# A change to a kernel

A Trainium2 kernel in Tile. Each change is traced through the code before it is run; then its result is given, and at the end why.

## The inputs

From the reference program:

~~~python
D_MODEL = 2048
BATCH = 1
SEQ = 256
DEPTH = 1
HEAD_DIM = 64
N_HEADS_TOTAL = D_MODEL // HEAD_DIM
MIX_WIDTH = N_HEADS_TOTAL * HEAD_DIM
N_NSA_HEADS = N_HEADS_TOTAL // 2
N_FOX_HEADS = N_HEADS_TOTAL - N_NSA_HEADS
NSA_GQA = 4
N_NSA_KV = N_NSA_HEADS // NSA_GQA
CMP_BLOCK = 32
CMP_STRIDE = 16
CMP_HIDDEN = 2 * HEAD_DIM
SLC_BLOCK = 64
SLC_TOP_N = 16
WINDOW = 512
Q_BLOCK = 128
SLC_Q_BLOCK = 64
REL_BUCKETS = 32
REL_MAX_DIST = 128
N_GROUPS = 4
EXPERTS_PER_GROUP = 8
N_EXPERTS = N_GROUPS * EXPERTS_PER_GROUP
EXPERT_TOP_K = 2
EXPERT_FF = D_MODEL // 4
NORM_EPS = 1e-6
NEG_INF = -1e30
FORCE_BONUS = 1e4
NSA_Q_COLS = N_NSA_HEADS * HEAD_DIM
NSA_KV_COLS = N_NSA_KV * HEAD_DIM
NSA_GATE_COLS = N_NSA_HEADS * 3
FOX_COLS = N_FOX_HEADS * HEAD_DIM
IN_SPLIT_SIZES = (NSA_Q_COLS,) + (NSA_KV_COLS,) * 6 + (NSA_GATE_COLS, FOX_COLS, FOX_COLS, FOX_COLS, N_FOX_HEADS)
IN_COLS = sum(IN_SPLIT_SIZES)
kernel_name = 'hybrid_nsa_fox_hmoe'
~~~

The reference program's inputs, by name, type and shape:

~~~text
x: float32 [1, 256, 2048]
attn_norm_w: float32 [1, 2048]
w_in: float32 [1, 2048, 5696]
cmp_pe_k: float32 [1, 32, 64]
cmp_pe_v: float32 [1, 32, 64]
cmp_k_w1: float32 [1, 2048, 128]
cmp_k_w2: float32 [1, 128, 64]
cmp_v_w1: float32 [1, 2048, 128]
cmp_v_w2: float32 [1, 128, 64]
rel_bias_table: float32 [32, 16]
fox_forget_b: float32 [1, 16]
nsa_out_norm_w: float32 [1, 1024]
fox_out_norm_w: float32 [1, 1024]
w_out: float32 [1, 2048, 2048]
ffn_norm_w: float32 [1, 2048]
router_group_w: float32 [1, 2048, 4]
router_group_b: float32 [1, 4]
router_expert_w: float32 [1, 2048, 32]
router_expert_b: float32 [1, 32]
expert_w_gate: float32 [1, 32, 2048, 512]
expert_w_up: float32 [1, 32, 2048, 512]
expert_w_down: float32 [1, 32, 512, 2048]
final_norm_w: float32 [2048]
~~~

## The kernel

This version passes the check below. Parts that the changes do not touch are left out, as marked.

~~~python
import math
from collections import deque
from contextlib import ExitStack
import numpy as np
import concourse.bass as bass
import concourse.tile as tile
from concourse import mybir
from concourse._compat import with_exitstack
F32 = mybir.dt.float32
F32R = mybir.dt.float32r
I32 = mybir.dt.int32
BF16 = mybir.dt.bfloat16
# ... lines 13 to 15 left out
PSUM = bass.MemoryType.PSUM
DRAM = bass.MemoryType.DRAM
P = 128
T = 256
D = 2048
# ... lines 21 to 24 left out
CAP = 64
# ... lines 26 to 37 left out
K_ID, K_IO, K_KEEP = 0, 128, 192
# ... lines 39 to 64 left out
def tile_kernel(ctx: ExitStack, tc: tile.TileContext, a: dict, out):
# ... lines 66 to 69 left out
    big = ctx.enter_context(tc.tile_pool(name="big", bufs=1, reuse_waits="tile"))
# ... lines 71 to 76 left out
    def bank(name, tag="b"):
        if tag == "o":
            return psa.tile([P, 512], F32, tag="o", name=name, bufs=1)
        return (psb if tag == "b" else psa).tile([P, 512], F32, tag=tag, name=name)
# ... lines 81 to 84 left out
    with tc.using_default_side("right"):
        fp = rt_st.enter_context(tc.tile_pool(name="fp", bufs=1))
        wk = rt_st.enter_context(tc.tile_pool(name="wk", bufs=2))
        ap_q = rt_st.enter_context(tc.tile_pool(name="ap_q", bufs=2))
    def m8(tag, name, shape, dt=F32):
        return big.tile([P, *shape], dt, tag=tag, name=name)
    def mm(o, l, r, start, stop):
        pe.matmul(o, l, r, start=start, stop=stop, skip_group_check=True)
    xs = [big.tile([P, D], F32, tag=f"s{t}", name=f"xs{t}") for t in range(2)]
# ... lines 94 to 103 left out
    ident = cst[:, K_ID:K_ID + P]
# ... lines 105 to 126 left out
    def stream_dma(i, part=None):
        if i >= len(items):
            return
        nm, src, _, _, jump = items[i]
        if not part:
            raws[i] = big.tile([P, 4, 512], F32, tag=f"r{i % 3}", name=f"raw_{nm}")
        dst, src = raws[i], src.rearrange("(k p) n -> p k n", p=P)
# ... lines 134 to 140 left out
    def stream_conv(h):
# ... lines 142 to 146 left out
        hi, lo = cv[:, 0], cv[:, 1]
# ... lines 148 to 152 left out
    units = deque()
# ... lines 154 to 181 left out
    def run_items(lo_i, hi_i, after=None):
        for i in range(lo_i, hi_i):
            _, _, chunk, post, _ = items[i]
            stream_dma(i + DMA_AHEAD)
            for kk in range(4):
# ... lines 187 to 189 left out
                hi, lo = halves[h]
                chunk(kk, hi[:, kk % 2, :], lo[:, kk % 2, :])
                background()
            if post is not None:
                post()
            if after is not None:
# ... lines 196 to 201 left out
    oraw = [m8(f"o{i}", f"oraw{i}", (8, T)) for i in range(2)]
# ... lines 203 to 205 left out
    rsb = fp.tile([P, T], F32, name="rsb")
    def square(t, n):
        ns = slice(n * 1024, (n + 1) * 1024)
        act.activation(oraw[0][:, 0:4, :].rearrange("p a b -> p (a b)"), xs[t][:, ns], AF.Square,
                       accum_out=ssx[:, t, n:n + 1])
    def x_rstd():
        dve.tensor_tensor(sx, ssx[:, :, 0], ssx[:, :, 1], ALU.add)
        rstd_of(rsx, sx, D, "vx")
    def x_rows():
        for t in range(2):
            dve.tensor_scalar(oraw[0][:, 4, t * P:(t + 1) * P], ident, rsx[:, t:t + 1], None, ALU.mult)
        yield
        yield
        brs = bank("brs", "s")
        mm(brs[:, :T], onesq, oraw[0][:, 4, :], True, True)
        act.copy(rsb, brs[:, :T])
    vec = cp.tile([P, 64], F32, name="vec")
    pv = bank("pv", "s")
    pe.transpose(pv[:, :64], vec_in[0:64, :], ident[:64, :64])
    act.copy(vec, pv[:, :64])
    w_attn, w_nsa, w_fox, pek, pev = vec[:, 0:16], vec[:, 16:24], vec[:, 24:32], vec[:, 32:48], vec[:, 48:64]
    def x_chunk(k):
        b = bank(f"xt{k}", "s")
        for t in range(2):
            pe.transpose(b[:, t * P:(t + 1) * P], xs[t][:, k * P:(k + 1) * P], ident)
        act.activation(xh(k), b[:, :T], AF.Copy, scale=w_attn[:, k:k + 1])
        dve.scalar_tensor_tensor(xl(k), b[:, :T], w_attn[:, k:k + 1], xh(k).bitcast(F32),
                                 ALU.mult, ALU.subtract)
    def t_mm(ps, col0, k, hi, lo, first):
        st = first and k == 0
        cs = slice(col0, col0 + P)
        mm(ps, hi[:, cs], xh(k), st, False)
        mm(ps, hi[:, cs], xl(k), False, False)
        mm(ps, lo[:, cs], xh(k), False, k == 15)
    def n_mm(ps, t, col0, n, k, hi, lo, first):
        st = first and k == 0
        tk = slice(t * P, (t + 1) * P)
        cs = slice(col0, col0 + n)
        mm(ps, xh(k)[:, tk], hi[:, cs], st, False)
        mm(ps, xh(k)[:, tk], lo[:, cs], False, False)
        mm(ps, xl(k)[:, tk], hi[:, cs], False, k == 15)
    def project(col, kind, name, post, jump=0):
        b = []
        def chunk(kg, kk, hi, lo):
            k = kg * 4 + kk
            if not b:
                b.extend(bank(f"{name}_ps{i}") for i in range(2))
            if kind == "T":
                for ct in range(4):
                    t_mm(b[ct // 2][:, (ct % 2) * T:(ct % 2) * T + T], ct * P, k, hi, lo, ct % 2 == 0)
            else:
                for ct in range(2):
                    t_mm(b[0][:, ct * T:ct * T + T], ct * P, k, hi, lo, ct == 0)
                for t in range(2):
                    n_mm(b[1][:, t * 256:t * 256 + 256], t, 256, 256, k, hi, lo, t == 0)
        for kg in range(4):
            items.append((f"{name}{kg}", w_in[kg * 512:(kg + 1) * 512, col:col + jump + (256 if jump else 512)],
                          lambda kk, hi, lo, kg=kg: chunk(kg, kk, hi, lo),
                          (lambda: post(b)) if kg == 3 else None, jump))
    kc2 = []
    def row_scale(dst, src, f=None, s0=0):
        n, c, w = src.shape
        r = rsb[0:n, s0:s0 + w].unsqueeze(1).broadcast_to([n, c, w])
        if f is None:
            dve.tensor_tensor(dst, src, r, ALU.mult)
# ... lines 271 to 278 stand in the diff
    def evac_kcv(b):
        yield from x_rows()
        yield
        act.activation(w64h, w64, AF.Copy)
        dve.tensor_tensor(w64l, w64, w64h.bitcast(F32), ALU.subtract)
        yield
        for i in range(2):
            kt = kc2[i]
            for gp in range(2):
                src = b[i][64 * gp:64 * gp + 64, :].rearrange("p (c t) -> p c t", c=2)
                row_scale(kt[0:64, gp::2, :], src)
                row_scale(kt[64:128, gp::2, 0:T - 1], src[:, :, 1:T], s0=1)
                yield
    gate = fp.tile([P, 2, 48], F32, name="gate")
    nc_dr = drp.tile([16, T], F32, name="nc_dr")
    rv_dr = drp.tile([16, 384], F32, name="rv_dr")
    fbb = fp.tile([P, 16], F32, name="fbb")
    oh = fp.tile([P, OHW], F32, name="oh")
    tab = fp.tile([P, 64], F32, name="tab")
    pool.memset(tab, 0.0)
    cb = fp.tile([P, 2, 8, 2, 16], F32, name="cb")
    w2 = fp.tile([P, 2, 2, 64], F32, name="w2")
# ... lines 301 to 312 left out
    def w1_loads():
        for i, nm in enumerate("kv"):
            w1 = oraw[i].rearrange("p a b -> p (a b)").rearrange("p (l h) -> p l h", l=16)
            sp.dma_start(w1, a[f"cmp_{nm}_w1"].rearrange("(l q) h -> q l h", q=P))
            w1s.append(w1)
# ... lines 318 to 320 left out
    def gates():
        w1_loads()
        bgt = bank("bgt", "o")
# ... lines 324 to 332 left out
        bg = bank("bg", "o")
        for t in range(2):
            pe.transpose(bg[:, t * 64:t * 64 + 64], gt[:, t * P:(t + 1) * P], ident[:64, :64])
        gf = vec_in.rearrange("p (t c) -> p t c", t=2)
        for t in range(2):
            dve.tensor_scalar(gf[:, t, :], bg[:, t * 64:t * 64 + 64], rsx[:, t:t + 1], None, ALU.mult)
        act.activation(gate, gf[:, :, 0:48], AF.Exp, scale=-1.0)
        z = fp.tile([P, 2, 16], F32, name="z")
        nz = fp.tile([P, 2, 16], F32, name="nz")
        for t in range(2):
            dve.tensor_tensor(z[:, t, :], gf[:, t, 48:64], fbb, ALU.add)
        dve.tensor_scalar(nz, z, -1.0, None, ALU.mult)
        dve.tensor_tensor(z, z, nz, ALU.min)
        act.activation(z, z, AF.Exp)
        act.activation(z, z, AF.Ln, bias=1.0)
        dve.tensor_scalar(gate, gate, 1.0, None, ALU.add)
        dve.reciprocal(gate, gate)
        dve.tensor_scalar(nz, nz, 0.0, None, ALU.max)
        dve.tensor_tensor(nz, nz, z, ALU.add)
        yield
        brv = bank("brv", "s")
        mm(brv[:16, 0:384], tab[0:32, 0:16], oh[0:32, 272 - 127:272 - 127 + 384], True, True)
        rv = gmem[0:16, 1280:1664]
        act.copy(rv[:, P:], brv[:16, P:384])
# ... lines 357 to 360 left out
        bc = bank("bc", "s")
# ... lines 362 to 366 left out
        act.copy(ncs, bc[:16, :T])
# ... lines 368 to 372 left out
        for t in range(2):
            bcb = bank(f"bcb{t}", "s")
# ... lines 375 to 377 left out
            for h in range(2):
                dve.tensor_tensor(cb[:, t, :, h, 0:NBLK],
                                  bcb[:, 0:T].rearrange("p (c r h) -> p h r c", c=16, h=2)[:, h, :, 0:NBLK],
                                  const(K_BM + 16 * t, NBLK).unsqueeze(1).broadcast_to([P, 8, NBLK]),
                                  ALU.add)
            yield
    kcd = fp.tile([P, 4, 2, 16], F32, name="kcd")
    pool.memset(kcd, 0.0)
    vcbd = []
    t_ = m8("m4", "scaled", (2, 4, 256))
    scaled, vcm = t_[:, 0], t_[:, 1].rearrange("p a b -> p (a b)").rearrange("p (g j c) -> p g j c", g=2, j=4)
    def compress():
        bks = []
        bkm = m8("m3", "bk", (2, 16, 64))
        for i, pv_ in enumerate((pek, pev)):
# ... lines 393 to 395 left out
            for g in range(4):
                src = bass.AP(tensor=kc2[i].tensor, offset=kc2[i].offset + g * T,
                              ap=[kc2[i].ap[0], [2, 16], [16, NBLK]])
                pool.tensor_tensor(bkg[:, :, g, 0:NBLK], src, pv_.unsqueeze(2).broadcast_to([P, 16, NBLK]), ALU.add)
            bks.append(bk)
        bh = bank("bhc", "s")
# ... lines 402 to 406 left out
        sg = wk.tile([P, P], F32, tag="pr", name="sg", bufs=4)
        act.activation(sg, bh[:, :P], AF.Exp, scale=-1.0)
        yield
        dve.tensor_scalar(sg, sg, 1.0, None, ALU.add)
        dve.reciprocal(sg, sg)
        dve.tensor_tensor(sg, bh[:, :P], sg, ALU.mult)
        yield
        yield
        bt = bank("bht", "s")
        pe.transpose(bt[:, :P], sg, ident)
        hk = wk.tile([P, 64], F32, tag="pr", name="hk", bufs=4)
        dve.tensor_copy(hk, bt[:, 0:64])
        hv = wk.tile([P, 4, 4, 16], F32, tag="pr", name="hv", bufs=4)
# ... lines 420 to 422 left out
        bkc = bank("bkc", "s")
        mm(bkc[:, :64], w2[:, 0].rearrange("p r d -> p (r d)"), hk, True, True)
        for h in range(2):
            hp = slice(64 * h, 64 * h + 64)
            dve.tensor_copy(kcd[hp, :, h, :], bkc[hp, :64].rearrange("p (g c) -> p g c", g=4))
        vc = vcm
        vcbd.append(vc)
        vmask = const(K_VM, 8).rearrange("p (j h) -> p j h", j=4).unsqueeze(3).broadcast_to([P, 4, 2, 64])
        for G in range(2):
            bvc = bank(f"bvc{G}", "s")
            mm(bvc[:, :P], hv[:, 2 * G:2 * G + 2].rearrange("p g r c -> p (g r c)"),
               w2[:, 1].rearrange("p r d -> p (r d)"), True, True)
            dve.tensor_tensor(vc[:, G].rearrange("p j (h d) -> p j h d", h=2),
                              bvc[:, :P].rearrange("p (h d) -> p h d", h=2).unsqueeze(1).broadcast_to([P, 4, 2, 64]),
                              vmask, ALU.mult)
        yield
    kp, vN = [], {}
    def split_k(tmp, br):
        khi, klo = (k[:, :, br, :] for k in kp)
        for gp in range(2):
            hp, op_ = slice(64 * gp, 64 * gp + 64), slice(64 - 64 * gp, 128 - 64 * gp)
            act.copy(khi[hp, gp::2, :], tmp[hp])
            dve.tensor_tensor(klo[hp, gp::2, :], tmp[hp], khi[hp, gp::2, :].bitcast(F32), ALU.subtract)
            yield
            for k in (khi, klo):
                act.copy(k[op_, gp::2, :], k[hp, gp::2, :].bitcast(F32))
                yield
    def post_kv(b, br):
        if not kp:
            kp.extend(m8(f"m{1 - i}", f"kT{i}", (4, 2, T), F32R) for i in range(2))
        tmp = scaled[:, 0:2, :]
        row_scale(tmp, b[0].rearrange("p (c t) -> p c t", c=2))
        splits.append(split_k(tmp, br))
        vt = fp.tile([P, 2, T], F32, name=f"vN{br}")
        for t in range(2):
# ... lines 458 to 465 stand in the diff
            bias = self.bias()
            st = wk.tile([P, 2, 2], F32, tag="st", name=f"st_{name}", bufs=3)
            sm = wk.tile([P, 2, 2], F32, tag="sm", name=f"sm_{name}", bufs=3)
            sps = [bank(f"s_{name}_{h}", "s") for h in range(2)]
            for t, c0, n in ((1, 0, T), (0, T, P)):
                prods = [self.qk(h, t, slice(0, n)) for h in range(2)]
                np_ = len(prods[0])
                for i in range(np_):
                    for h in range(2):
                        mm(sps[h][:, c0:c0 + n], *prods[h][i], t == 1 and i == 0, i == np_ - 1)
            self.p = []
            parts = ((1, slice(0, T)), (0, slice(T, T + P)))
            for h in range(2):
                pr = wk.tile([P, 384], F32, tag="pr", name=f"pr_{name}_{h}", bufs=4)
                for t, cs in parts:
                    dve.tensor_tensor_reduce(out=pr[:, cs], in0=sps[h][:, cs], in1=bias[h][t], scale=-1.0,
                                             scalar=3.0e38, op0=ALU.add, op1=ALU.min, accum_out=st[:, h, t:t + 1])
                    act.activation(pr[:, cs], pr[:, cs], AF.Exp, bias=st[:, h, t:t + 1], scale=-1.0,
                                   accum_out=sm[:, h, t:t + 1])
                self.p.append(pr)
# ... lines 486 to 583 stand in the diff
        for h in range(2):
            hp, op_ = slice(64 * h, 64 * h + 64), slice(64 - 64 * h, 128 - 64 * h)
            act.copy(qs[hp, j:j + 2, h, :], s_[hp, j:j + 2, :])
            dve.tensor_tensor(qs[op_, j:j + 2, h, :], s_[hp, j:j + 2, :], qs[hp, j:j + 2, h, :].bitcast(F32),
                              ALU.subtract)
    def split_q_later(b, q, qs):
        yield
        split_q(q, qs, 2)
        yield
    pTc = {}
    gb = gate.rearrange("p t (h b) -> p h t b", b=3)
    biases = {}
    def compressed(G, q):
        csc = bank(f"csc{G}", "s")
        for t in range(2):
            for r in range(4):
                o0 = (t * 4 + r) * 32
                mm(csc[:, o0:o0 + 32], q[:, r, t * P:(t + 1) * P],
                   kcd[:, 2 * G + r // 2].rearrange("p h c -> p (h c)"), t == 0 and r == 0, True)
        yield
        scs = wk.tile([P, 16, 16], F32, tag="scs", name=f"scs{G}", bufs=1)
        mx = wk.tile([P, 16], F32, tag="mx", name=f"mx{G}", bufs=1)
        ss = wk.tile([P, 16], F32, tag="ss", name=f"ss{G}", bufs=1)
        pcm = wk.tile([P, 2, P], F32, tag="pcm", name=f"pcm{G}", bufs=1)
        pool.memset(pcm, 0.0)
        scv = scs[:, :, 0:NBLK]
        for t in range(2):
            dve.tensor_tensor(scv[:, 8 * t:8 * t + 8],
                              csc[:, P * t:P * t + P].rearrange("p (u c) -> p u c", c=16)[:, :, 0:NBLK],
                              cb[:, t, 4 * G:4 * G + 4].rearrange("p r h c -> p (r h) c")[:, :, 0:NBLK], ALU.add)
        dve.tensor_reduce(mx, scv, AX.X, ALU.max)
        dve.tensor_scalar(mx, mx, -1e29, None, ALU.max)
        dve.tensor_tensor(scv, scv, mx.unsqueeze(2).broadcast_to([P, 16, NBLK]), ALU.subtract)
        yield
        act.activation(scv, scv, AF.Exp)
        yield
        dve.tensor_reduce(ss, scv, AX.X, ALU.add)
        dve.tensor_scalar(ss, ss, 1e-30, None, ALU.max)
        dve.reciprocal(ss, ss)
        dve.tensor_tensor(ss.rearrange("p (t h) -> p t h", t=2), ss.rearrange("p (t h) -> p t h", t=2),
                          gate.rearrange("p t (h b) -> p t h b", b=3)[:, :, 8 * G:8 * G + 8, 0], ALU.mult)
        dve.tensor_tensor(pcm.rearrange("p t (h c) -> p (t h) c", c=16)[:, :, 0:NBLK], scv,
                          ss.unsqueeze(2).broadcast_to([P, 16, NBLK]), ALU.mult)
        for _ in range(4):
            yield
        bpt = bank(f"bpt{G}", "s")
        for t in range(2):
            pe.transpose(bpt[:, t * P:(t + 1) * P], pcm[:, t], ident)
        pt = fp.tile([P, T], F32, name=f"pTc{G}")
        act.copy(pt, bpt[:, :T])
        pTc[G] = pt
        yield
    def nsa_bias(g):
        if g not in biases:
            bias = ap_q.tile([P, 4, T], F32, tag="m6", name=f"bias{g}", bufs=2)
            act.dma_start(bias, bass.AP(tensor=rv_dr.tensor, offset=rv_dr.offset + 4 * g * 384,
                                        ap=[[1, P], [384, 4], [1, T]]))
            biases[g] = bias
        return biases[g]
    def post_q(b, G):
        q = scaled
        qs = m8(f"m{2 + G}", f"q{G}", (4, 2, T), F32R)
        evac_q(b, q, 0)
        split_q(q, qs, 0)
        evac_q(b, q, 1)
        misc.append(split_q_later(b, q, qs))
        misc.append(compressed(G, q))
        for j in range(4):
            p = 4 * G + j
# ... lines 653 to 666 stand in the diff
            act.dma_start(fb[:, :, 0:2, :].rearrange("p h a b -> p h (a b)"),
                          bass.AP(tensor=nc_dr.tensor, offset=nc_dr.offset + 2 * p * T,
                                  ap=[[0, P], [T, 4], [1, T]]))
            cm = const(K_CM, P).unsqueeze(1).broadcast_to([P, 4, P])
            pool.tensor_tensor(fb[:, :, 2, :], fb[:, :, 0, :], cm, ALU.add)
            pool.tensor_tensor(fb[:, :, 1, :], fb[:, :, 1, :], cm, ALU.add)
            biases["f", p] = fb
        return biases["f", p]
    fx = {}
    def post_fkv(b, G, hf):
        kv = fkv(G, hf)
        row_scale(kv[:, 0:2, :], b[0].rearrange("p (c t) -> p c t", c=2))
        for t in range(2):
            act.activation(kv[:, 2 + t, :], b[1][:, t * 256:t * 256 + 256], AF.Copy, scale=rsx[:, t:t + 1])
        q = fx[G]
        for j in range(2):
            p = 4 * G + 2 * hf + j
            pair = {"i": 8 + p}
            hs = [2 * j, 2 * j + 1]
            def bias_of(p=p, hs=hs, nxt=j == 1):
                fb = fox_bias(p - p % 2)
                if nxt and p < 7:
                    fox_bias(p + 1)
                return [(fb[:, hh, 2, :], fb[:, hh, 0:2, :].rearrange("p a b -> p (a b)")) for hh in hs]
            def qk(h, t, keys, j=j):
                hp = slice(64 * h, 64 * h + 64)
                return [(q[hp, 2 * hf + j, t * P:(t + 1) * P], kv[hp, j, keys])]
# ... lines 694 to 700 stand in the diff
            fmem[tag] = m8(tag, f"fox_{tag}", (2, 4, T))
        return fmem[tag][:, half]
    def post_fq(b, G):
        fx[G] = fox_mem(("m2", "m3")[G], G)
        for i in range(2):
            evac_q(b, fx[G], i)
    def fkv(G, hf):
        return fox_mem(*(("m2", 1), ("m3", 0), ("m1", 0), ("m1", 1))[2 * G + hf])
    project(C_KC, "T", "kcv", post_kcv)
    project(C_KS, "TN", "kvs", lambda b: post_kv(b, 0))
    project(C_KW, "TN", "kvw", lambda b: post_kv(b, 1))
    for G in range(2):
        project(C_Q + 512 * G, "T", f"q{G}", lambda b, G=G: post_q(b, G))
    for G in range(2):
        project(C_FQ + 512 * G, "T", f"fq{G}", lambda b, G=G: post_fq(b, G))
        for hf in range(2):
            c = 512 * G + 256 * hf
            project(C_FK + c, "TN", f"fkv{G}{hf}", lambda b, G=G, hf=hf: post_fkv(b, G, hf), C_FV - C_FK)
# ... lines 719 to 722 left out
    def router_loads():
        sp.dma_start(fw.rearrange("p (j i) -> p j i", j=4), a["ffn_norm_w"].rearrange("(j p i) -> p j i", p=P, i=4))
        for nm, c0, n in (("group", 0, 4), ("expert", 4, 32)):
            st = scaled.rearrange("p a b -> p (a b)")[:, 16 * c0:16 * (c0 + n)].rearrange("p (j i n) -> p j i n", j=4, i=4)
            sp.dma_start(st.rearrange("p j i n -> p j (i n)"),
                         a[f"router_{nm}_w"].rearrange("(j p i) n -> p j (i n)", p=P, i=4))
            pool.tensor_copy(wr[:, :, c0:c0 + n], st.rearrange("p j i n -> p (j i) n"))
            sp.dma_start(rb[:, c0:c0 + n], a[f"router_{nm}_b"].rearrange("(o h) -> o h", o=1).broadcast_to([P, n]))
    def split_o(i):
        wv = (w_nsa, w_fox)[i // 8][:, i % 8:i % 8 + 1]
        act.activation(ob["hi"][i // 8][:, i % 8, :], oraw[i // 8][:, i % 8, :], AF.Copy, scale=wv)
        dve.scalar_tensor_tensor(ob["lo"][i // 8][:, i % 8, :], oraw[i // 8][:, i % 8, :], wv, ob["hi"][i // 8][:, i % 8, :].bitcast(F32),
                                 ALU.mult, ALU.subtract)
        ob["split"] += 1
    def o_split(part):
        for i, nm in enumerate(("hi", "lo")):
            ob.setdefault(nm, []).append(big.tile([P, 8, T], F32R, tag=f"x{2 * i + part}", name=f"o{nm}{part}"))
# ... lines 740 to 742 left out
    def rs_o(part):
        bs = bank(f"bs{part}", "s")
        for t in range(2):
            mm(bs[:, t:t + 1], sq[:, part, t * P:(t + 1) * P], ones, t == 0, True)
        sso = cp.tile([P, 2], F32, name=f"sso{part}")
        dve.tensor_copy(sso, bs[:, 0:2])
        rstd_of(rso[:, 2 * part:2 * part + 2], sso, 1024, f"vo{part}")
    def out_block(part, n):
        b = []
        ns = slice(n * 512, (n + 1) * 512)
        def chunk(kg, kk, hi, lo):
            if not b:
                b.extend(bank(f"wo{part}{n}{t}") for t in range(2))
            k = part * 8 + kg * 4 + kk
            st, en = kg + kk == 0, kg == 1 and kk == 3
            oh_, ol_ = ob["hi"][part], ob["lo"][part]
            ki = k % 8
            for t in range(2):
                tk = slice(t * P, (t + 1) * P)
                mm(b[t], oh_[:, ki, tk], hi, st, False)
                mm(b[t], oh_[:, ki, tk], lo, False, False)
                mm(b[t], ol_[:, ki, tk], hi, False, en)
        def post():
            for t in range(2):
                dve.scalar_tensor_tensor(xs[t][:, ns], b[t], rso[:, 2 * part + t:2 * part + t + 1], xs[t][:, ns],
                                         ALU.mult, ALU.add)
            if part == 1:
                if n == 3:
                    ob["jk"] = big.tile([P, 8, T], F32, tag="c0", name="jk")
                    pool.memset(ob["jk"][:, 4, :], 0.0)
                misc.append(logits(n))
        for kg in range(2):
            r0 = part * 1024 + kg * 512
            items.append((f"wo{part}{n}{kg}", w_out[r0:r0 + 512, ns],
                          lambda kk, hi, lo, kg=kg: chunk(kg, kk, hi, lo), post if kg == 1 else None, 0))
    for part in range(2):
        for n in range(4):
            out_block(part, n)
    hh = []
    def split_h(n, eng):
# ... lines 783 to 792 stand in the diff
            ob["lg"] = bank("blg", "o")
        blg = ob["lg"]
        hT = fs.tile([P, 4, T], F32, tag="hT", name=f"hT{n}")
        if n < 3:
            yield
        for t in range(2):
            jk = (hT if n < 3 else ob["jk"])[:, 2 * t:2 * t + 2, :].rearrange("p i s -> p (i s)")
            act.activation(jk, xs[t][:, ns], AF.Square, accum_out=ssh[:, t, n:n + 1])
        fwb = fw[:, 4 * n:4 * n + 4]
        for t in range(2):
            tk = slice(t * P, (t + 1) * P)
            b = bank(f"bt{n}{t}", "s").rearrange("p (i s) -> p i s", i=4)
            for i in range(4):
                pe.transpose(b[:, i, :], xs[t][:, n * 512 + i:(n + 1) * 512:4], ident)
            m = 2 if t and n == 3 else 4
            dve.tensor_tensor(hT[:, 0:m, tk], b[:, 0:m], fwb[:, 0:m].unsqueeze(2).broadcast_to([P, m, P]), ALU.mult)
            for i in range(m, 4):
                act.activation(hT[:, i, tk], b[:, i], AF.Copy, scale=fwb[:, i:i + 1])
            if n < 3:
                yield
        if n < 3:
            yield
            split_h(n, dve)
            for _ in range(3):
                yield
        for ts in ((slice(0, P), slice(P, T)) if n == 3 else (slice(0, T),)):
# ... lines 819 to 824 left out
    def load_in(nm, w, pr):
        for j in range(4):
            for e in range(2):
                loads.append(((nm, pr, j, e), w[2 * pr + e, j * 512:(j + 1) * 512, :].rearrange("(p i) f -> p (i f)", i=4)))
    load_in("g", w_g, 0)
    for pr in range(16):
        load_in("u", w_u, pr)
        if pr < 15:
            load_in("g", w_g, pr + 1)
            for i in range(4):
                for e in range(2):
                    loads.append((("d", pr, i, e), w_d[2 * pr + e].rearrange("(p i) f -> p i f", i=4)[:, i, :]))
        else:
            for c0, cw in LAST:
                for e in range(2):
                    loads.append((("d", pr, c0, e),
                                  w_d[2 * pr + e].rearrange("(p i) f -> p i f", i=4)[:, :, c0:c0 + cw]))
    loads.append((("fnw",), a["final_norm_w"].rearrange("(o h) -> o h", o=1).broadcast_to([P, D])))
# ... lines 843 to 850 left out
    def expert_load():
# ... lines 852 to 856 left out
        key, src = loads[k]
        t_ = slot(ring_slot(k), [P, D], "_".join(map(str, ("e",) + key)))
        if len(src.shape) == 3:
            t_ = t_[:, :src.shape[1] * src.shape[2]].rearrange("p (i n) -> p i n", i=src.shape[1])
        sp.dma_start(t_, src)
        wt[key] = t_
# ... lines 863 to 875 left out
    for i in range(4):
        _, _, chunk, post, _ = items[i]
        if i:
            stream_dma(i + DMA_AHEAD)
        for kk in range(4):
# ... lines 881 to 900 left out
            hi, lo = halves[h]
# ... lines 902 to 959 left out
    def small(*shape):
        n = math.prod(shape)
        t_ = room[:, left[0]:left[0] + n]
# ... lines 963 to 973 left out
    for lg, c0, c1 in ((lge, 4, 36), (lgg, 0, 4)):
        for t in range(2):
            dve.scalar_tensor_tensor(lg[:, t, :], blg[:, t * 64 + c0:t * 64 + c1], rsh[:, t:t + 1], rb[:, c0:c1],
                                     ALU.mult, ALU.add)
    def first_max(src):
        m, n = src.shape[1:]
        mx, eq, mi = small(m), small(m, n), small(m)
        yield mx, eq
        dve.tensor_reduce(mx, src, AX.X, ALU.max)
        yield
        dve.tensor_tensor(eq, src, mx.unsqueeze(2).broadcast_to([P, m, n]), ALU.is_equal)
        yield
        dve.scalar_tensor_tensor(eq, eq, -1000.0, const(K_I8, n).unsqueeze(1).broadcast_to([P, m, n]),
                                 ALU.mult, ALU.add)
# ... lines 988 to 997 left out
    for _ in range(5):
# ... lines 999 to 1001 left out
    dve.scalar_tensor_tensor(em2, oh1, 3.0 * NEG, el, ALU.mult, ALU.add)
    eg = small(2, 4)
    dve.tensor_tensor(eg, lgg, mg.unsqueeze(2).broadcast_to([P, 2, 4]), ALU.subtract)
    act.activation(eg, eg, AF.Exp)
# ... lines 1006 to 1010 left out
    dve.tensor_tensor(e2, m2, m1, ALU.subtract)
    act.activation(e2, e2, AF.Exp)
    next(s_2)
    dve.tensor_reduce(pg, eg, AX.X, ALU.add)
# ... lines 1015 to 1017 left out
    dve.tensor_scalar(wa, e2, 1.0, None, ALU.add)
# ... lines 1019 to 1023 left out
    dve.tensor_tensor(s12, oh1, oh2, ALU.add)
    dve.tensor_tensor(pairs(sel), s12, ohg8, ALU.mult)
    brk = bank("brk", "s")
# ... lines 1027 to 1032 left out
    dve.tensor_tensor(pgs, ohg, pg.unsqueeze(2).broadcast_to([P, 2, 4]), ALU.mult)
    dve.tensor_tensor(wa, wa, pgs.rearrange("p t g -> p (t g)"), ALU.mult)
    dve.scalar_tensor_tensor(rkm, brk[:, 0:64].rearrange("p (t e) -> p t e", t=2), 1.0, sel, ALU.add, ALU.mult)
    s1 = one_hots(rkm[:, :, 0:4])
    dve.tensor_tensor(wb, wa, e2, ALU.mult)
    dve.tensor_tensor(oh1, oh1, wa.unsqueeze(2).broadcast_to([P, NG, 8]), ALU.mult)
    dve.tensor_tensor(oh2, oh2, wb.unsqueeze(2).broadcast_to([P, NG, 8]), ALU.mult)
    dve.tensor_tensor(pairs(comb), oh1, oh2, ALU.add)
# ... lines 1041 to 1043 left out
    def largest_slot():
        brm = psm.tile([P, 512], F32, tag="A", name="brm")
        dve.tensor_reduce(rm1, rkm, AX.XY, ALU.max)
        pe.transpose(brm[0:1, 0:P], rm1, ident)
        dve.tensor_reduce(rm2, brm[0:1, 0:P], AX.X, ALU.max)
        dve.tensor_copy(rmx, rm2)
    ps_st.close()
    fs_st.close()
    mp = ctx.enter_context(tc.tile_pool(name="mp", bufs=2, reuse_waits="tile"))
    psm = ctx.enter_context(tc.tile_pool(name="psm", bufs=2, space=PSUM, reuse_waits="tile"))
    ring["ready"] = NS
    used(0)
    rc = mp.tile([P, 2, 32, 2], F32, tag="rc", name="rc", bufs=1)
    rsb2 = rsh.unsqueeze(2).broadcast_to([P, 2, 32])
    dve.tensor_tensor(rc[:, :, :, 0], comb, rsb2, ALU.mult)
    dve.tensor_copy(rc[:, :, :, 1], rsb2)
    def gather_j(nm_, xg, s1, j, n):
        xt_ = mp.tile([P, 4, 4 * CAP], F32, tag="xg", name=f"xg{nm_}{j}", bufs=4)
        xg.append(xt_)
        m = n * CAP
        per = 512 // m
        for i0 in range(0, 4, per):
            bx = psm.tile([P, 512], F32, tag="A", name=f"bx{nm_}{j}{i0}")
# ... lines 1067 to 1073 stand in the diff
    def flip(nm_, s1, h, rc_):
        bt = psm.tile([P, 512], F32, tag="A", name=f"bsc{nm_}")
        for t in range(2):
            pe.transpose(bt[:, t * P:(t + 1) * P], s1[:, t, 2 * h:2 * h + 2].rearrange("p e c -> p (e c)").bitcast(F32),
                         ident)
        for e in range(2):
            for t in range(2):
                mm(bt[CAP * e:CAP * e + CAP, T:T + 2], s1[:, t, 2 * h + e].bitcast(F32), rc_[:, t, e, :], t == 0, t == 1)
        scT = mp.tile([P, T], F32R, tag="scT", name=f"scT{nm_}", bufs=3)
        act.copy(scT, bt[:, :T])
        c2 = mp.tile([P, 2], F32, tag="c2", name=f"c2{nm_}", bufs=3)
        act.copy(c2, bt[:, T:T + 2])
        return scT, c2
    def half_in(nm_, nm, xg, h, w, done=None, b=None, js=range(4), between=None):
        if b is None:
            b = psm.tile([P, 512], F32, tag="GU", name=f"b{nm}{nm_}")
        for j in js:
            for i in range(4):
                for e in range(2):
                    hs = slice(CAP * e, CAP * e + CAP)
                    mm(b[hs, :], xg[j][:, i, P * h + CAP * e:P * h + CAP * e + CAP], w(j, e)[:, i * 512:(i + 1) * 512],
                       j + i == 0, j == 3 and i == 3)
            if done is not None:
                done()
            if between is not None:
# ... lines 1099 to 1101 left out
    def gated(bg_, c2):
        if not hids:
            hids.append(slot(TEMP[0], [P, 4, 512], "hids"))
        hids.append(hids[0][:, len(hids) % 2])
        act.activation(hids[-1], bg_, AF.Silu, scale=c2[:, 1:2])
        return hids[-1]
    def times(hg, bu_, c2):
        dve.scalar_tensor_tensor(hg, bu_, c2[:, 0:1], hg, ALU.mult, ALU.mult)
    def hidden_t(nm_, hg, k):
        bh = psm.tile([P, 512], F32, tag="A", name=f"bh{nm_}")
        for i in range(4):
            pe.transpose(bh[:, i * P:(i + 1) * P], hg[:, i:512:4], ident)
        hT = hids[0][:, 2 + k].rearrange("p (i s) -> p i s", i=4)
        act.copy(hT, bh.rearrange("p (i s) -> p i s", i=4))
        return hT
    def down(nm_, hT, w, done=None):
        by = [psm.tile([P, 512], F32, tag="Y", name=f"by{nm_}{n}", bufs=4) for n in range(4)]
        for i in range(4):
            for n in range(4):
                for e in range(2):
                    hs = slice(CAP * e, CAP * e + CAP)
                    mm(by[n][hs, :], hT[:, i, hs], w(i, e)[:, n * 512:(n + 1) * 512], i == 0, i == 3)
            if done is not None:
                done()
        if not ys:
            ys.append(slot(TEMP[3], [P, 2, 2, 512], "ys", F32R))
            y.extend(slot(TEMP[1 + t], [P, D], f"y{t}") for t in range(2))
        return by
    def split_y(by, n):
        hi, lo = ys[0][:, n % 2, 0], ys[0][:, n % 2, 1]
        act.copy(hi, by[n])
        dve.tensor_tensor(lo, by[n], hi.bitcast(F32), ALU.subtract)
    def scatter_n(nm_, scT, n, base):
        ns = slice(n * 512, (n + 1) * 512)
        for t in range(2):
            bo = psm.tile([P, 512], F32, tag="A", name=f"bo{nm_}{n}{t}")
# ... lines 1138 to 1145 stand in the diff
    def down_cols(nm_, hT, w, c):
        if not yc:
            yc.append(slot(TEMP[3], [P, D], "yc"))
        c0, cw = c
        by = psm.tile([P, 512], F32, tag="Y", name=f"by{nm_}{c0}", bufs=4)
        for i in range(4):
            for e in range(2):
                hs = slice(CAP * e, CAP * e + CAP)
                mm(by[hs, :cw], hT[:, i, hs], w(c0, e)[:, i, :], i == 0, i == 3)
        act.copy(yc[0][:, c0:c0 + cw], by[:, :cw])
    def scatter_cols(nm_, scT, c):
        c0, cw = c
        for t in range(2):
            bo = psm.tile([P, 512], F32, tag="A", name=f"bo{nm_}{c0}{t}")
            mm(bo[:, :cw], scT[:, t * P:(t + 1) * P].bitcast(F32), yc[0][:, c0:c0 + cw], True, True)
            dve.tensor_tensor(y[t][:, c0:c0 + cw], y[t][:, c0:c0 + cw], bo[:, :cw], ALU.add)
    def pair_rc(pr):
        return rc[:, :, 2 * pr:2 * pr + 2, :]
    xg = []
# ... lines 1165 to 1173 left out
    for pr in range(16):
# ... lines 1175 to 1177 left out
        more = h == 1 and pr < 15
# ... lines 1179 to 1181 left out
        def in_u(j):
            if by is not None and j in (0, 2):
# ... lines 1184 to 1196 left out
        def in_g(j):
            if j == 0:
                got.append(hidden_t(nm_, hg, h))
# ... lines 1200 to 1210 left out
    def final(nm_, cols, fnw, o, begin, end):
# ... lines 1212 to 1216 left out
        for ci, c in enumerate(cols):
            for _ in range(2 if ci == 2 else 1):
                if ci < n - 1:
                    begin(next(ahead))
            if ci == n - 2:
                dve.tensor_reduce(sy, ssy[:, :, 0:ci], AX.X, ALU.add)
                dve.tensor_scalar(sy, sy, 1.0 / D, EPS, ALU.mult, ALU.add)
            end(c)
            ns = slice(c[0], c[0] + c[1])
            last = ci == n - 1
            for t in range(2):
                jk = hids[0][:, t, :c[1]]
                if last and t:
                    dve.scalar_tensor_tensor(jk, y[t][:, ns], 1.0, y[t][:, ns], ALU.mult, ALU.mult,
                                             accum_out=ssy[:, t, ci:ci + 1])
                else:
                    act.activation(jk, y[t][:, ns], AF.Square, accum_out=ssy[:, t, ci:ci + 1])
            if last:
# ... lines 1235 to 1239 left out
        for n in range(4):
            ns = slice(n * 512, (n + 1) * 512)
# ... lines 1242 to 1250 left out
    with tc.If(over >= CAP + 1):
        for r in range(1, T // CAP):
            with tc.For_i(0, 32, 2) as e0:
# ... lines 1254 to 1264 left out
                def dyn(w, j, e, down_=False):
                    t_ = slot(next(turn), [P, D], f"dyn{nm_}{j}{e}")
                    if down_:
                        src = w[bass.ds(e0 + e, 1)].rearrange("o (p i) f -> p i (o f)", i=4)[:, j, :]
                    else:
                        src = w[bass.ds(e0 + e, 1), j * 512:(j + 1) * 512, :].rearrange("o (p i) f -> p (o i f)", i=4)
# ... lines 1271 to 1320 left out
~~~

## The check

Each version is built for the chip and then run in the instruction-level simulator with its race detector on. The run must end, and the outputs must be finite and agree with the reference within bounds. A version can fail by a data race, a semaphore race, a deadlock, NaN or inf, wrong values, a read of memory that it has not written, or a refusal by the build. The simulator fills memory that was never written with NaN and refuses most reads of bytes that still belong to an earlier tile. Tile gives a tile its slot at its first write; tiles of one tag take their slots in the order in which the code first writes them, while other ready work may be reordered; a deadlock over slots is found when the kernel is built. The race detector takes semaphore waits and drains, with what follows from them, as order. Queue order serves between TensorE's matmuls and transposes, except in the row-tile case below; on another engine it does not order a compute instruction's write after an earlier compute instruction's read, whatever the distance. It also counts as data races, when nothing orders them, two engines on one PSUM bank and 32-partition quadrant, reads included; two matmuls from different row tiles of one tiling mode into one bank and quadrant; and two Pool instructions in which different Q7 cores both read or both write the same 16 partitions, the cores being counted from each operand's start partition. A wait on an engine's compute instruction covers its earlier compute instructions. Most reads of SBUF or PSUM bytes last written under another tensor's name are refused, padding included.

## Change 1, to the kernel above

~~~diff
--- before.py
+++ after.py
@@ -271,8 +271,7 @@
         else:
             dve.scalar_tensor_tensor(dst, src, f, r, ALU.mult, ALU.mult)
     def post_kcv(b):
-        t_ = fp.tile([P, 2, 4, T], F32, name="kc2")
-        kc2.extend(t_[:, i] for i in range(2))
+        kc2.extend(ap_q.tile([P, 4, T], F32, tag="m6", name=f"kc2{i}", bufs=2) for i in range(2))
         misc.append(evac_kcv(b))
         misc.append(gates())
         misc.append(compress())
@@ -458,8 +457,20 @@
             act.activation(vt[:, t, :], b[1][:, t * 256:t * 256 + 256], AF.Copy, scale=rsx[:, t:t + 1])
         vN[br] = vt
     sq = fp.tile([P, 2, T], F32, name="sq")
+    def pair_end(i, oT):
+        if i < 8:
+            G, j = divmod(i, 4)
+            mm(oT[:, :T], vcbd[0][:, G, j, :], pTc[G], False, True)
+        act.copy(oraw[i // 8][:, i % 8, :], oT[:, :T])
+        part = i // 8
+        if i % 8 == 0:
+            pool.tensor_tensor(sq[:, part, :], oraw[i // 8][:, i % 8, :], oraw[i // 8][:, i % 8, :], ALU.mult)
+        else:
+            s2 = wk.tile([P, T], F32, tag="pcm", name=f"s2_{i}", bufs=1)
+            pool.tensor_tensor(s2, oraw[i // 8][:, i % 8, :], oraw[i // 8][:, i % 8, :], ALU.mult)
+            pool.tensor_tensor(sq[:, part, :], sq[:, part, :], s2, ALU.add)
     class Unit:
-        def __init__(self, name, qk, bias, v, gmul, first, last, pair):
+        def __init__(self, name, qk, bias, v, pair):
             self.__dict__.update(locals())
         def a(self):
             name = self.name
@@ -486,98 +497,82 @@
             for h in range(2):
                 dve.tensor_scalar(sm[:, h], sm[:, h], 1e-30, None, ALU.max)
                 dve.reciprocal(sm[:, h], sm[:, h])
-                if self.gmul is not None:
-                    dve.tensor_tensor(sm[:, h], sm[:, h], self.gmul[:, h], ALU.mult)
                 for t, cs in parts:
                     dve.tensor_scalar(self.p[h][:, cs], self.p[h][:, cs], sm[:, h, t:t + 1], None, ALU.mult)
         def b(self):
-            self.t = []
+            self.t = wk.tile([P, 2, 384], F32, tag="pT", name=f"pT_{self.name}")
             for h in range(2):
                 pr = self.p[h]
                 tp = bank(f"t_{self.name}_{h}", "s")
                 pe.transpose(tp[:, P:2 * P], pr[:, 0:P], ident)
                 pe.transpose(tp[:, 2 * P:3 * P], pr[:, P:2 * P], ident)
                 pe.transpose(tp[:, 0:P], pr[:, 2 * P:3 * P], ident)
-                pT = wk.tile([P, 384], F32, tag="pT", name=f"pT_{self.name}_{h}", bufs=6)
-                (act.copy if h else dve.tensor_copy)(pT, tp[:, 0:384])
-                self.t.append(pT)
+                (act.copy if h else dve.tensor_copy)(self.t[:, h], tp[:, 0:384])
         def c(self):
-            pr = self.pair
-            if self.first:
-                pr["o"] = bank(f"o{pr['i']}", "o")
-            oT = pr["o"]
-            hp = [slice(0, 64), slice(64, 128)]
-            nsa = pr["i"] < 8
+            i = self.pair["i"]
+            oT = bank(f"o{i}", "o")
             for h in range(2):
-                mm(oT[hp[h], 0:T], self.v[h][0], self.t[h][:, 0:T], self.first, False)
+                mm(oT[64 * h:64 * h + 64, 0:T], self.v[h][0], self.t[:, h, 0:T], True, False)
             for h in range(2):
-                mm(oT[hp[h], P:T], self.v[h][1], self.t[h][:, T:T + P], False, self.last and not nsa)
-            if self.last:
-                self.done(oT)
-        def done(self, oT):
-            i = self.pair["i"]
-            if i < 8:
-                G, j = divmod(i, 4)
-                mm(oT[:, :T], vcbd[0][:, G, j, :], pTc[G], False, True)
-            act.copy(oraw[i // 8][:, i % 8, :], oT[:, :T])
-            part = i // 8
-            if i % 8 == 0:
-                pool.tensor_tensor(sq[:, part, :], oraw[i // 8][:, i % 8, :], oraw[i // 8][:, i % 8, :], ALU.mult)
-            else:
-                s2 = wk.tile([P, T], F32, tag="pcm", name=f"s2_{i}", bufs=1)
-                pool.tensor_tensor(s2, oraw[i // 8][:, i % 8, :], oraw[i // 8][:, i % 8, :], ALU.mult)
-                pool.tensor_tensor(sq[:, part, :], sq[:, part, :], s2, ALU.add)
-    class Head(Unit):
-        def __init__(self, name, h, q, g, bias, gmul, pair):
+                mm(oT[64 * h:64 * h + 64, P:T], self.v[h][1], self.t[:, h, T:T + P], False, True)
+            pair_end(i, oT)
+    class Tile:
+        def __init__(self, name, t, q, g, bias, gmul, pair):
             self.__dict__.update(locals())
         def a(self):
-            name, h, g = self.name, self.h, self.g
-            hp = slice(64 * h, 64 * h + 64)
+            name, t, g = self.name, self.t, self.g
             bias = self.bias()
+            n = P + t * P
             st = wk.tile([P, 2, 2], F32, tag="st", name=f"st_{name}", bufs=3)
             sm = wk.tile([P, 2, 2], F32, tag="sm", name=f"sm_{name}", bufs=3)
-            sps = {t: bank(f"s_{name}_{t}", "s") for t in (1, 0)}
+            sps = [bank(f"s_{name}_{h}", "s")[:, 0:2 * n] for h in range(2)]
             for i in range(2):
-                for t in (1, 0):
-                    n = P + t * P
-                    o = sps[t][:, 0:2 * n].rearrange("p (b k) -> p b k", b=2)
-                    q = self.q[:, h, t * P:(t + 1) * P]
-                    if i == 0:
-                        mm(o, q, kp[0][:, g, :, 0:n], True, False)
-                    else:
-                        mm(o, q[hp], kp[1][hp, g, :, 0:n], False, True)
-            self.p = [wk.tile([P, 384], F32, tag="pr", name=f"pr_{name}_{b}", bufs=4) for b in range(2)]
-            for t, cs in ((1, slice(0, T)), (0, slice(T, T + P))):
-                n = P + t * P
-                for b in range(2):
-                    pr = self.p[b]
-                    dve.tensor_tensor_reduce(out=pr[:, cs], in0=sps[t][:, b * n:(b + 1) * n], in1=bias[t], scale=-1.0,
-                                             scalar=3.0e38, op0=ALU.add, op1=ALU.min, accum_out=st[:, b, t:t + 1])
-                    act.activation(pr[:, cs], pr[:, cs], AF.Exp, bias=st[:, b, t:t + 1], scale=-1.0,
-                                   accum_out=sm[:, b, t:t + 1])
+                for h in range(2):
+                    hp = slice(64 * h, 64 * h + 64) if i else slice(0, P)
+                    mm(sps[h].rearrange("p (b k) -> p b k", b=2), self.q[hp, h, t * P:(t + 1) * P],
+                       kp[i][hp, g, :, 0:n], i == 0, i == 1)
+            self.p = [wk.tile([P, 2, n], F32, tag="pr", name=f"pr_{name}_{h}", bufs=4) for h in range(2)]
+            for h in range(2):
+                pr = self.p[h]
+                for r in range(2):
+                    dve.tensor_tensor_reduce(out=pr[:, r], in0=sps[h][:, r * n:(r + 1) * n], in1=bias[h], scale=-1.0,
+                                             scalar=3.0e38, op0=ALU.add, op1=ALU.min, accum_out=st[:, h, r:r + 1])
+                    act.activation(pr[:, r], pr[:, r], AF.Exp, bias=st[:, h, r:r + 1], scale=-1.0,
+                                   accum_out=sm[:, h, r:r + 1])
             dve.tensor_scalar(sm, sm, 1e-30, None, ALU.max)
             dve.reciprocal(sm, sm)
             dve.tensor_tensor(sm, sm, self.gmul, ALU.mult)
-            for t, cs in ((1, slice(0, T)), (0, slice(T, T + P))):
-                for b in range(2):
-                    dve.tensor_scalar(self.p[b][:, cs], self.p[b][:, cs], sm[:, b, t:t + 1], None, ALU.mult)
+            for h in range(2):
+                for r in range(2):
+                    dve.tensor_scalar(self.p[h][:, r], self.p[h][:, r], sm[:, h, r:r + 1], None, ALU.mult)
         def b(self):
-            super().b()
-            self.pair[self.h] = self.t
+            t, pr = self.t, self.pair
+            if t:
+                pr["pT"] = wk.tile([P, 2, 2, 384], F32, tag="pT", name=f"pT_{self.name}")
+                for h in range(2):
+                    tp = bank(f"t_{self.name}_{h}", "s")
+                    for r in range(2):
+                        for k in range(2):
+                            pe.transpose(tp[:, T * r + P * k:T * r + P * k + P], self.p[h][:, r, k * P:(k + 1) * P], ident)
+                    (act.copy if h else dve.tensor_copy)(pr["pT"][:, h, :, P:], tp.rearrange("p (r k) -> p r k", r=2))
+            else:
+                tp = bank(f"t_{self.name}", "s")
+                for h in range(2):
+                    for r in range(2):
+                        pe.transpose(tp[:, T * h + P * r:T * h + P * r + P], self.p[h][:, r], ident)
+                act.copy(pr["pT"][:, :, :, 0:P], tp.rearrange("p (h r k) -> p h r k", h=2, r=2))
         def c(self):
-            if self.h == 0:
+            if self.t:
                 return
-            pr = self.pair
-            i, g = pr["i"], self.g
-            oT = bank(f"o{i}", "o")
-            hp = [slice(0, 64), slice(64, 128)]
+            pT, g = self.pair["pT"], self.g
+            oT = bank(f"o{self.pair['i']}", "o")
             for b in range(2):
                 v = [vN[b][:, t, 64 * g:64 * g + 64] for t in range(2)]
                 for h in range(2):
-                    mm(oT[hp[h], 0:T], v[0], pr[h][b][:, 0:T], b == 0, False)
+                    mm(oT[64 * h:64 * h + 64, 0:T], v[0], pT[:, h, b, 0:T], b == 0, False)
                 for h in range(2):
-                    mm(oT[hp[h], P:T], v[1], pr[h][b][:, T:T + P], False, False)
-            self.done(oT)
+                    mm(oT[64 * h:64 * h + 64, P:T], v[1], pT[:, h, b, T:T + P], False, False)
+            pair_end(self.pair["i"], oT)
     def evac_q(b, q, i):
         row_scale(q[:, 2 * i:2 * i + 2, :], b[i].rearrange("p (c t) -> p c t", c=2), 0.125)
     def split_q(s_, qs, j):
@@ -653,14 +648,14 @@
             g = p // 2
             pair = {"i": p}
             hs = [2 * (j % 2), 2 * (j % 2) + 1]
-            for h in range(2):
-                def bias_of(g=g, hh=hs[h], nxt=j % 2 == 1):
+            for t in (1, 0):
+                def bias_of(t=t, g=g, hs=hs, nxt=j % 2 == 1):
                     bi = nsa_bias(g)
                     if nxt:
                         nsa_bias(g + 1) if g < 3 else fox_bias(0)
-                    return bi[:, hh, P - 1::-1], bi[:, hh, T - 1::-1]
-                units.append(Head(f"n{p}{h}", h, qs[:, j], g, bias_of,
-                                  gate.rearrange("p t (h b) -> p h b t", b=3)[:, 2 * p + h, 1:3, :], pair))
+                    return [bi[:, hh, t * P + P - 1::-1] for hh in hs]
+                units.append(Tile(f"n{p}{t}", t, qs[:, j], g, bias_of,
+                                  gate.rearrange("p t (h b) -> p t h b", b=3)[:, t, 2 * p:2 * p + 2, 1:3], pair))
     def fox_bias(p):
         if ("f", p) not in biases:
             fb = ap_q.tile([P, 4, 3, P], F32, tag="m6", name=f"fb{p}", bufs=2)
@@ -694,7 +689,7 @@
             units.append(Unit(f"f{p}", qk, bias_of,
                               [[kv[:, 2 + t, 64 * (2 * j + h):64 * (2 * j + h) + 64] for t in range(2)]
                                for h in range(2)],
-                              None, True, True, pair))
+                              pair))
     fmem = {}
     def fox_mem(tag, half):
         if tag not in fmem:
@@ -783,10 +778,12 @@
         if not hh:
             hh.extend([m8(tag, f"hh{t}{k}", (D,), F32R) for k, tag in enumerate(HH[t])] for t in range(2))
         ns = slice(n * 512, (n + 1) * 512)
-        for t in range(2):
-            act.copy(hh[t][0][:, ns], xs[t][:, ns])
-        for t in range(2):
-            eng.tensor_tensor(hh[t][1][:, ns], xs[t][:, ns], hh[t][0][:, ns].bitcast(F32), ALU.subtract)
+        src = [xs[t][:, ns].rearrange("p (q i) -> p i q", i=4) for t in range(2)]
+        for t in range(2):
+            act.copy(hh[t][0][:, ns].rearrange("p (i q) -> p i q", i=4), src[t])
+        for t in range(2):
+            eng.tensor_tensor(hh[t][1][:, ns].rearrange("p (i q) -> p i q", i=4), src[t],
+                              hh[t][0][:, ns].bitcast(F32).rearrange("p (i q) -> p i q", i=4), ALU.subtract)
     def logits(n):
         ns = slice(n * 512, (n + 1) * 512)
         if n == 0:
@@ -1067,7 +1064,7 @@
             for t in range(2):
                 for k in range(2):
                     for i in range(i0, i0 + per):
-                        mm(bx[:, (i - i0) * m:(i - i0 + 1) * m], hh[t][k][:, j * 512 + i:(j + 1) * 512:4],
+                        mm(bx[:, (i - i0) * m:(i - i0 + 1) * m], hh[t][k][:, j * 512 + i * P:j * 512 + (i + 1) * P],
                            s1[:, t, 0:n].rearrange("p e c -> p (e c)"), i == i0 and t + k == 0, t + k == 2)
             dve.tensor_tensor(xt_[:, i0:i0 + per, 0:m], bx.rearrange("p (i s) -> p i s", i=per),
                               fw[:, 4 * j + i0:4 * j + i0 + per].unsqueeze(2).broadcast_to([P, per, m]), ALU.mult)
@@ -1138,8 +1135,10 @@
             for k in range(2):
                 mm(bo, scT[:, t * P:(t + 1) * P], ys[0][:, n % 2, k], k == 0, k == 1)
             if base is None:
-                dve.tensor_tensor(y[t][:, ns], hh[t][0][:, ns].bitcast(F32), bo, ALU.add)
-                pool.tensor_tensor(y[t][:, ns], y[t][:, ns], hh[t][1][:, ns].bitcast(F32), ALU.add)
+                hi, lo = (hh[t][k][:, ns].bitcast(F32).rearrange("p (i q) -> p i q", i=4) for k in range(2))
+                yp = y[t][:, ns].rearrange("p (q i) -> p i q", i=4)
+                dve.tensor_tensor(yp, hi, bo.rearrange("p (q i) -> p i q", i=4), ALU.add)
+                pool.tensor_tensor(yp, yp, lo, ALU.add)
             else:
                 dve.tensor_tensor(y[t][:, ns], base[t][:, ns], bo, ALU.add)
     yc = []
~~~

### Trace

1. The hunks in order.
- `post_kcv`: `kc2` leaves `fp` and becomes two `ap_q` tiles `[P,4,T]`, tag `m6`, `bufs=2`, the tag of `bias{g}` and `fb{p}`.
- `pair_end`: the body of `done` moved out; `Unit` loses `gmul`, `first`, `last`.
- `Unit.b/c`: one `pT` tile `[P,2,384]`, no `bufs=6`; `oT` from tag `o`, start `True`.
- `Head` becomes `Tile`, one unit per token tile `t`: `pr` `[P,2,n]`, `pT` `[P,2,2,384]`, new transposes into `s` banks.
- `post_q`: loop `t in (1, 0)`, new bias slices and gate view.
- FoX `Unit` call: fewer arguments.
- `split_h`: `hh` written in `(i q)` order.
- `gather_j`: contiguous `hh` slices.
- `scatter_n`: permuted views of `hh`, `y`, `bo`.

2. Slots of `m6`. Does `kc2` block the bias tiles for ever? First writes: `kc20`, `kc21` in `evac_kcv`, then `bias0`, `bias1`..`bias3`, `fb0`. `bias0` needs the release of `kc20`, whose last reader is the `pool.tensor_tensor(bkg...)` in `compress`. Those adds need `kc2`, `pek`/`pev` and an `m3` tile, none of which depends on a unit. `compressed(G, q)` reads `kcd`, so `compress` already had to be traced before it. The draining of `misc` is left out. No cycle shows. The slot size stays at the 6144 B of `fb` (4·3·128·4); `fp` loses 8192 B.

3. The raw access pattern on `kc2[i]`. `offset + g*T`, `ap=[kc2[i].ap[0], [2,16], [16,NBLK]]` takes its partition step from the tile itself, so the shorter row follows. With (256−32)/16+1 = 15 blocks the highest element in a group is 30 + 14·16 = 254. Partitions 64:128 are written on `0:T-1`, that is 0..254; column 255 is never addressed, only even columns are. The highest flat index is 768+254 = 1022 < 1024. Every read byte is written under the new name.

4. Space. `pT`: before 6 × 1536 = 9216 B; now `wk` default `bufs=2` × max(3072, 6144) = 12288 B, up 3072. `pr`: 4 × 1536 becomes 4 × 2048 (`[P,2,256]`), up 2048. Growth 5120 B against 8192 B freed on the same right side: net −3072 B.

5. `pT` slots. NSA: `Tile(p,1).b` allocates and first writes it, `Tile(p,0).b` fills the rest, `Tile(p,0).c` reads it last. Pair p+2 allocates four units after pair p's first unit, three units after the reader's own `b`. Before, six tiles held three Head units, with `c` of h=1 reading two of them; the new two slots hold four units, which is looser. FoX: two tiles per unit in six slots gave three units; now two. `f(p+2).b` needs `f(p).c`. With an a/b/c pipeline of one step between stages, `c(p)` is traced before `b(p+2)`. The scheduler `background()` is left out, so its depth cannot be counted; the printed lines show no cycle.

6. Scores in `Tile.a`. t=1: n=256, `sps[h]` is 512 columns, one full bank; t=0: 256 columns. Order: i=0 h=0, i=0 h=1 (128 rows, start), i=1 h=0 (rows 0:64), i=1 h=1 (rows 64:128). Do different row tiles meet in a bank? The two 64-row matmuls go to `sps[0]` and `sps[1]`, separate live tiles and separate banks. Within a bank the pair is one 128-row and one 64-row matmul, different tiling modes, which queue order covers. Across units a reused bank is a new tile behind a release. The products are `q[:,h]·kp[0]` over 128 rows plus `q[hp]·kp[1][hp]`; `q[hp]` and `kp[1][hp]` share the start partition 64h.

7. Bias and gate. `bi[:, hh, t*P+P-1::-1]`: t=0 starts at 127, length 128; t=1 starts at 255, length 256; each equals n, and `hh = hs[h]` selects the head. `st`/`sm` are indexed `[h, r]`, all four entries written by `accum_out`. `gmul` is `[:, t, 2p:2p+2, 1:3]` of `p t h b`, shape `[P,2,2]` as (h, branch); p=7 reaches heads 14, 15 of 16. It matches `sm`.

8. Layout of `pT`. `c` reads `0:T` against `v[0]` (key block 0, tokens 0..255) and `T:T+P` against `v[1]` into `oT[..., P:T]`. t=1: `tp` column `T*r + P*k` holds branch r, key block k for tokens 128..255; viewed `[P,2,256]`, it lands in `[:, h, :, 128:384]`, so k=0 at 128:256 and k=1 at 256:384. t=0: column `T*h + P*r` gives 0, 128, 256, 384, the `(h r k)` order, into `[..., 0:P]`. All 384 columns of each (h, r) are written, t=1 first since the loop is `(1, 0)`. Each `tp` bank has one reader: VectorE for h=0, ScalarE for h=1 or t=0.

9. Flags on `oT`. The Trainium skill, page "PSUM — Partial Sum Buffer", states that a first matmul clears the written-bits of the bank only on the quadrants it writes. h=0 starts on partitions 0:64, h=1 on 64:128, so neither clears the other; both set columns 0:256, and later matmuls add. In `pair_end` the compressed term adds on all 128 partitions for i<8. For FoX, i = 8+p ≥ 8 skips it, and the old values `first=True`, `last and not nsa = True` equal the new constants.

10. Pool instructions in `pair_end`: all operands start at partition 0, the body is the old `done` line for line, called at the end of `c` with the same i; Tile orders `s2` and `sq` by their data dependencies. No wait is removed.

11. `hh` permutation. After `split_h`, `hh[n*512 + i*128 + q] = xs[n*512 + 4q + i]`. `gather_j` formerly read `j*512+i :: 4`, elements 4q+i; it now reads `j*512 + i*128 + q`, the same values. j=3, i=3 gives 1920:2048, in range. All 512 columns of each block are written.

12. `scatter_n`, `base is None`. `yp[p,i,q] = y[4q+i]`, `bo` viewed the same way, `hi[p,i,q] = hh[i*128+q]`, the high part of `x[4q+i]`: sums align. The VectorE op has one PSUM input and an fp32 SBUF output; the Pool op touches only SBUF `y` and `hh`. The strided write covers all of `y[t][:, ns]`. Whether lines 1253 to 1320 or other omitted parts read `hh` directly is not printed; the printed route is through `gather_j` and `scatter_n`.

13. Weighing. No printed line yields a certain fault. The possible ones are a slot deadlock on `pT` with two slots for FoX units (step 5) and a late `compress` against `bias0` (step 2), both decided by omitted scheduling code. The riskiest new access is the raw read of `kc2[i]` in a rotating slot, closed by `row_scale(kt[64:128, gp::2, 0:T - 1], ...)` covering column 254. The forecast is a pass.

Verdict before the run: it passes the check (chance of passing: 77 in 100).

### Result

The version passed the check.

## Why change 1 passed

A near version failed with a data race:

~~~text
PsumBankConflict: PSUM bank conflict (core 0): PE WRITE(s_n00_0_1511) and the earlier PE WRITE(s_n00_0_1511) both use PSUM bank 5, partitions 0-31, and nothing orders them: the earlier instruction is PE instruction #987 and engine PE is only synchronized with PE instructions through #927. PSUM collision: two Tensor Engine matmuls from different row tiles (stationary operands at SBUF partitions 0 and 64, tiling mode 64x128) write the same PSUM bank quadrant (partitions 0-127 and 0-127) without ordering. The PE array runs different row tiles of one tiling mode concurrently; on trn2 this is NRT error 1004 (PSUM_COLLISION) at 4 or more fp32 columns per matmul and silently wrong sums at 1-2 colum [cut]
~~~

From that version to this one:

~~~diff
--- before.py
+++ after.py
@@ -526,11 +526,10 @@
             st = wk.tile([P, 2, 2], F32, tag="st", name=f"st_{name}", bufs=3)
             sm = wk.tile([P, 2, 2], F32, tag="sm", name=f"sm_{name}", bufs=3)
-            b = [bank(f"s_{name}_{i}", "s") for i in range(1 + t)]
-            sps = [b[t * h][:, (1 - t) * T * h:(1 - t) * T * h + 2 * n] for h in range(2)]
+            sps = [bank(f"s_{name}_{h}", "s")[:, 0:2 * n] for h in range(2)]
             for i in range(2):
                 for h in range(2):
                     hp = slice(64 * h, 64 * h + 64) if i else slice(0, P)
                     mm(sps[h].rearrange("p (b k) -> p b k", b=2), self.q[hp, h, t * P:(t + 1) * P],
-                       kp[i][hp, g, :, 0:n], i == 0 and (t == 1 or h == 0), i == 1)
+                       kp[i][hp, g, :, 0:n], i == 0, i == 1)
             self.p = [wk.tile([P, 2, n], F32, tag="pr", name=f"pr_{name}_{h}", bufs=4) for h in range(2)]
             for h in range(2):
~~~

The tightest place is the score matmuls in `Tile.a`. For `i == 1` the stationary operand `self.q[hp, h, ...]` has 64 rows: SBUF partitions 0:64 for h=0 and 64:128 for h=1. These are two row tiles of one tiling mode, and both write output partitions 0 to 127. The rule comes from the message and from the Trainium skill, page "PSUM — Partial Sum Buffer": different row tiles of one tiling mode must not write one bank and quadrant without ordering, and queue order does not provide it.

The line that holds is `sps = [bank(f"s_{name}_{h}", "s")[:, 0:2 * n] for h in range(2)]`. Each head gets its own tile, hence its own bank, even at t=0, where only 256 of 512 columns are used. Within a bank a 128-row matmul is followed by a 64-row one, a different tiling mode.

The near version allocated `range(1 + t)` banks. At t=0 both heads shared `b[0]`, columns 0:256 and 256:512. The message names that tile, `s_n00_0` (pair 0, t=0), in bank 5, with stationary operands at partitions 0 and 64 in mode 64x128: the two `i == 1` matmuls. Disjoint columns did not separate them. With a bank per head, the start flag `i == 0` clears only that head's bank.

The trace in hindsight. Step 6 decided it: it asked whether row tiles meet in a bank and closed on `sps[0]` and `sps[1]` being separate tiles. Step 5 is right in "which is looser". Six old slots held three Head units at once; pair p's four tiles were released at `c` of its second Head, and the second Head of pair p+1 needed that release, two units later. The new `Tile(p+2,1).b` needs it three units later, so the new layout is looser by one unit. Steps 2, 5 and 12 rested on left-out lines (`misc` draining, `background()`, other readers of `hh`); step 3 derived `NBLK` = 15. The pass settles the `m6` and `pT` slot doubts for the build; the chip is not run.

To carry over. When attention units are regrouped so that two heads' 64-row matmuls (stationary operands at partitions 0 and 64) run back to back, check for every tile size, the short one included, that each writes its own PSUM tile; disjoint columns of one bank do not separate row tiles.
